# A change to a kernel

A Trainium2 kernel in raw Bass. Each change is traced through the code before it is run; then its result is given, and at the end why.

## The inputs

From the reference program:

~~~python
D_MODEL = 1024
BATCH = 1
SEQ = 1024
DEPTH = 1
PLE_DIM = 256
GRID_W = 64
H_DIFF = 4
DH_DIFF = 64
DV_DIFF = 2 * DH_DIFF
H_NA = 8
DH_NA = 64
WIN_R = 8
WIN_C = 16
N_BUCKETS = 32
MAX_DIST = 128
Q_BLOCK = 128
W_A = H_DIFF * DV_DIFF
W_B = H_NA * DH_NA
D_MIX = W_A + W_B
SPLITS = (
    2 * H_DIFF * DH_DIFF,
    2 * H_DIFF * DH_DIFF,
    W_A,
    W_A,
    W_B,
    W_B,
    W_B,
    W_B,
)
D_IN = sum(SPLITS)
EPS = 1e-6
NEG = -1e30
_first_inputs = first_inputs
_narrow_inputs = first_inputs
DEPTH_2 = 2
SSM_GROUP = 16
N_GROUPS = D_MODEL // SSM_GROUP
SSM_STATE = 64
DT_MIN = 1e-3
DT_MAX = 1e-1
N_HEADS = 8
QK_NOPE = 128
QK_ROPE = 64
V_HEAD = 128
Q_LORA = 384
KV_LORA = 256
ROPE_THETA = 10000.0
SM_SCALE = (QK_NOPE + QK_ROPE) ** -0.5
NEG_INF = -1e30
D_FF = 4 * D_MODEL
N_A_LAYERS = DEPTH_2 // 2
N_B_LAYERS = DEPTH_2 - N_A_LAYERS
DN_ALPHA = (2 * DEPTH_2) ** 0.25
DN_BETA = (8 * DEPTH_2) ** -0.25
LN_EPS = 1e-5
RMS_EPS = 1e-6
_drawn_inputs = setup_inputs
def setup_inputs(seed=0):
    out = dict(first_inputs(seed))
    for name, value in second_inputs(seed + 1).items():
        if name != "x":
            out[name + "_2"] = value
    return out
def setup_inputs(seed=0):
    import zlib
    import numpy as np
    out = dict(_drawn_inputs(seed))
    spreads = {}
    factors = {'ssm_lam_re_2': 8.0,
     'ssm_lam_im_2': 2.829,
     'ssm_log_dt_2': 2.872,
     'ssm_b_re_2': 3.937,
     'ssm_b_im_2': 3.941,
     'ssm_c_re_2': 4.003,
     'ssm_c_im_2': 3.935,
     'kv_norm_g_2': 8.0,
     'q_norm_g_2': 8.0}
    for name, (base, spread) in spreads.items():
        noise = np.random.default_rng([zlib.crc32(name.encode()), seed]).standard_normal(out[name].shape)
        drawn = base * np.exp(spread * noise) if base else spread * noise
        out[name] = __import__('jax').numpy.asarray(drawn.astype(out[name].dtype))
    for name, factor in factors.items():
        out[name] = (out[name] * factor).astype(out[name].dtype)
    return out
~~~

## The kernel

This version passes the check below. Parts that the changes do not touch are left out, as marked.

~~~python
from contextlib import ExitStack
import numpy as np
import concourse.bass as bass
from concourse import mybir
F32 = mybir.dt.float32
F32R = mybir.dt.float32r
I32 = mybir.dt.int32
ALU = mybir.AluOpType
ACT = mybir.ActivationFunctionType
AX_X = mybir.AxisListType.X
P = 128
SEQ = 1024
D = 1024
NT = SEQ // P
KT = D // P
HALF = 512
# ... lines 17 to 20 left out
NEG = -1e30
H_DIFF, DH = 4, 64
H_NA = 8
GRID_W, WIN_R, WIN_C = 64, 8, 16
LAM_INIT = 0.8 - 0.6
PLE = 256
N_GROUPS, GCH, NST = 64, 16, 64
# ... lines 28 to 30 left out
N_HEADS, NOPE, ROPE, VH = 8, 128, 64, 128
# ... lines 32 to 45 left out
class Pair:
    def __init__(self, hi, lo):
        self.hi, self.lo = hi, lo
    def at(self, *idx):
        return Pair(self.hi[idx], self.lo[idx])
def f32(ap):
    return ap.bitcast(F32)
def mm3(nc, out, a, b, start, stop):
    nc.tensor.matmul(out, a.hi, b.hi, start=start, stop=False)
    nc.tensor.matmul(out, a.hi, b.lo, start=False, stop=False)
    return nc.tensor.matmul(out, a.lo, b.hi, start=False, stop=stop)
def stay_awake(nc, chip, bank, count, col=0):
# ... lines 58 to 61 left out
        self.nc, self.ctx, self.count = nc, ctx, 0
        self.ps = ctx.enter_context(nc.psum_tensor("banks", [P, 8, HALF], F32))
        self.held = nc.alloc_semaphore(name="held")
        self.ident = self.at("ident", 206, [P, P])
# ... lines 66 to 68 left out
    def at(self, name, kb, shape, dt=F32):
        self.count += 1
        return self.nc.alloc_sbuf_tensor_at(f"{name}_{self.count}", shape, dt, offset=int(BASE + kb * KB))
# ... lines 72 to 75 left out
def sems(nc, ctx, prefix, names):
    made = [nc.alloc_semaphore(name=f"{prefix}_{n}") for n in names.split()]
    USED.extend(made)
    return made
# ... lines 80 to 86 left out
class RowNorm:
    def __init__(self, nc, chip, tag, gain, shift, x, dst=None, banks=(4, 5, 6, 7)):
        self.nc, self.chip, self.x, self.dst, self.banks = nc, chip, x, dst, banks
# ... lines 90 to 95 left out
        self.landed, self.stat, self.var, self.cen, self.root, self.scaled, self.done = sems(
            nc, None, tag, "landed stat var cen root scaled done")
# ... lines 98 to 102 left out
        for dst, src in zip((self.gtile, self.btile), self.params):
# ... lines 104 to 139 left out
    def bank(self, j, q):
# ... lines 141 to 143 left out
    def turn(self, pe, j):
        pe.wait_ge(self.done, j + 1)
        if j >= 2:
            pe.wait_ge(self.lo, 2 * j - 2)
        for q in range(2):
            for k in range(4):
                last = self.nc.tensor.transpose(self.bank(j, q)[:, k * P:(k + 1) * P],
                                                self.x[:, j, (4 * q + k) * P:(4 * q + k + 1) * P], self.chip.ident[:, :])
            last.then_inc(self.turned, 1)
# ... lines 153 to 165 left out
def token_rows(t, h, j):
    return t[:, bass.ds(h, 1), :].rearrange("p a (r c) -> p (a c) r", r=NT)[:, j * (P // NT):(j + 1) * (P // NT), :]
class Stream:
    def __init__(self, nc, chip, ctx, tag, kb, kt, cols, sources, per=1):
# ... lines 170 to 177 left out
        self.landed, self.hi, self.split = sems(nc, ctx, tag, "landed hi split")
        self.begun = False
    def load(self, eng, n, first=False):
        if not first:
            eng.wait_ge(self.split, n)
        for dst, src in self.sources(self.raw, n):
# ... lines 184 to 196 left out
    def do_split(self, pool, n, b, done=None):
# ... lines 198 to 221 left out
        self.landed, self.hi, self.split = sems(nc, None, tag, "landed hi split")
        self.begun = False
    def load(self, eng, n, first=False):
        if not first:
            eng.wait_ge(self.landed, 16 * self.per * n)
        for dst, src in self.sources(self.raws[n % 2], n):
# ... lines 228 to 244 left out
        self.nc, self.chip, self.io = nc, chip, io
        at = chip.at
# ... lines 247 to 254 left out
        self.at = at("probsT", 120, [P, 2, SEQ])
# ... lines 256 to 275 left out
        self.mx, self.z, self.r, self.rs = (take((2, 2)) for _ in range(4))
# ... lines 277 to 300 left out
def stage_mixers(nc, chip, io, ws, x1, x_rows):
# ... lines 302 to 325 left out
    def pair_rows(cs, k):
        a, b = sorted(c % 3 for c in cs)
        hi = m.win_hi[:, 16 * a + k:16 * b + k + 1:16 * (b - a), :]
        first, last = (Mixers.LOWS[n] - Mixers.LOWS[0] + k for n in (a, b))
        return Pair(hi, m.win_lo[:, first:last + 1:last - first, :])
    def banked(cs, c):
        part = sorted(x % 3 for x in cs).index(c % 3)
# ... lines 333 to 344 left out
        rows = chip.ps[:, 4, :] if UNITS[u][0] == "D" else m.yu[:, 4 * q:4 * q + 4, :].rearrange("p n i -> p (n i)")
# ... lines 346 to 348 left out
    with ExitStack() as ctx:
# ... lines 350 to 352 left out
        (s_load, s_const, s_ident, s_pad, s_rpb, s_wide, s_bst, s_gl, s_gs, s_xg, s_v, s_e, s_cm, s_bv, s_sed, s_lam) = sems(
            nc, ctx, "mxc", "load const ident pad rpb wide bst gl gs xg v e cm bv sed lam")
        (s_xs, s_xe, s_xp, s_xn, s_xt, s_xh, s_xl) = sems(nc, ctx, "mxn", "xs xe xp xn xt xh xl")
        (s_whi, s_split, s_p, s_pe, s_sq, s_red, s_rp, s_qn, s_qt, s_qh, s_ql) = sems(
            nc, ctx, "mxp", "whi split p pe sq red rp qn qt qh ql")
# ... lines 358 to 360 left out
        (s_sig, s_gm, s_gate, s_yt, s_yg, s_yh, s_yl, s_yd, s_back, s_x1, s_nr) = sems(
            nc, ctx, "mxy", "sig gm gate yt yg yh yl yd back x1 nr")
        block = ctx.enter_context(nc.Block())
# ... lines 364 to 565 left out
        def _(pe):
# ... lines 567 to 605 left out
            def scores(g):
# ... lines 607 to 610 left out
                if kind_of(g) == "D":
                    parts = [(h * HALF, HALF, h) for h in range(2)]
                    first = 0
                else:
                    first, n, _ = grid_keys(t)
                    parts = [(0, HALF, 0), (HALF, P, 1)][:1 + (n == 5)]
# ... lines 617 to 771 left out
        def _(act):
# ... lines 773 to 845 left out
            def out_hi(u, q):
# ... lines 847 to 850 left out
                if u < NU - 1:
                    if q == 0 and u:
                        act.wait_ge(s_yd, 32 * u)
                    dst = m.yst.hi[:, :]
                else:
                    dst = m.yt.hi[:, column_block(u), :]
# ... lines 857 to 936 left out
        def _(dve):
# ... lines 938 to 1013 left out
            def evacuate(g):
                dve.wait_ge(s_t, 2 * g + 2)
                dst = m.at[:, g % 2, HALF:SEQ] if kind_of(g) == "D" else m.at[:, 1, 0:HALF]
# ... lines 1017 to 1143 left out
def product_stream(nc, chip, tag, w, raw, order, first, second, third):
# ... lines 1145 to 1148 left out
    both, bufs = [], []
    for part in range(2):
        a, c = (at[part] if isinstance(at, tuple) else at + size * part for at in (first, third))
        low, last = min(a, c), abs(a - c) // size
        span = chip.at(f"{tag}w_span{part}", low, [P, last + 1, KT, CH], F32R)
        both.append(span[:, 0:last + 1:last, :, :].rearrange("p a k n -> p k a n"))
        bufs.append([span[:, (at - low) // size, :, :] for at in (a, c)])
    ws.bufs[0], ws.bufs[2] = (Pair(bufs[0][n], bufs[1][n]) for n in range(2))
    ws.both = Pair(*both)
    return ws
class Ready:
    def __init__(self, loads, splits, first_half, second_half):
        self.loads, self.splits, self.halves = loads, splits, (first_half, second_half)
def wait_all(eng, waits):
    for sem, value in waits:
        eng.wait_ge(sem, value)
class Product:
    CHUNKS = D // CH
# ... lines 1167 to 1173 stand in the diff
        for n in range(1, self.CHUNKS):
            self.ws.load(sp, n)
    def pool(self, pool):
        wait_all(pool, self.ready.splits)
# ... lines 1178 to 1180 left out
    def tile(self, out, n, b, j):
        for k in range(KT):
            last = mm3(self.nc, out, self.rows.at(slice(None), k, slice(j * P, j * P + P)),
                       self.ws.bufs[b].at(slice(None), k, slice(None)), k == 0, k == KT - 1)
        return last
    def step(self, j, k):
        return mm3(self.nc, self.chip.ps[:, j, 0:CH], self.rows.at(slice(None), k, slice(j * P, j * P + P)),
# ... lines 1188 to 1193 left out
        self.begun = j + 1
    def pe(self, pe):
        ps, norm = self.chip.ps, self.norm
        for n in range(2):
            pe.wait_ge(self.ws.split, n + 1)
            for j in range(NT):
                if n:
                    pe.wait_ge(self.added, j + 1)
                elif j % 4 == 0:
                    wait_all(pe, self.ready.halves[j // 4])
# ... lines 1204 to 1229 left out
    def dve(self, dve, between=None):
        def add(u, cols, bank):
            dve.wait_ge(self.mm, u + 1)
            xx = self.x[:, u % NT, cols]
# ... lines 1234 to 1239 stand in the diff
        for j in range(NT):
            add(self.narrow + j, slice(HALF, D), self.chip.ps[:, j % 4, :])
            dve.wait_ge(self.added, self.narrow + j + 1)
# ... lines 1243 to 1255 left out
class S5:
    def __init__(self, chip):
        self.chip = chip
        at = chip.at
# ... lines 1260 to 1274 left out
        self.first = at("p_first", -6, [P, S5_PB, CL, GCH])
# ... lines 1276 to 1280 left out
        self.landed, self.made, kept0, kept1, self.summed, self.k = sems(chip.nc, None, "t5", "landed made kept0 kept1 summed k")
        self.kept = kept0, kept1
    COPIES = 2 * CL
    ORDER = (2, 3, 4, 5, 6, 7, 0, 1)
# ... lines 1285 to 1293 left out
    def in_products(self, pool, i):
        tt, b, dst = self.chip.nc.gpsimd.tensor_tensor, self.ORDER[i], self.early[i % 2]
        rows, shape = slice(b * S5_PB, (b + 1) * S5_PB), [P, S5_PB, CL, GCH]
# ... lines 1297 to 1317 left out
        rows, shape = slice(b * S5_PB, (b + 1) * S5_PB), [P, S5_PB, CL + 1, GCH]
# ... lines 1319 to 1335 left out
def stage_mixer_product(nc, chip, io, ws, yt, x, xt, pt, t, then):
# ... lines 1337 to 1340 left out
    with ExitStack() as ctx:
        s_mm, s_ev, s_tr, s_v, s_e, s_ap, s_bb, s_cc, s_p, s_pn, s_ph, s_pl, s_t, s_hi, s_lo = sems(
# ... lines 1343 to 1347 left out
        block = ctx.enter_context(nc.Block())
# ... lines 1349 to 1352 left out
        def bank(j, h):
# ... lines 1354 to 1385 left out
        def _(pe):
# ... lines 1387 to 1402 left out
            def turn(j):
                if j >= 2:
                    pe.wait_ge(s_lo, 2 * j - 2)
                pe.wait_ge(s_ev, narrow + j + 1)
                for h in range(2):
                    for k in range(4):
                        last = nc.tensor.transpose(bank(j, h)[:, k * P:(k + 1) * P],
                                                   x[:, j, (4 * h + k) * P:(4 * h + k + 1) * P], chip.ident[:, :])
                    last.then_inc(s_t, 1)
# ... lines 1412 to 1489 left out
        def _(dve):
# ... lines 1491 to 1513 left out
            def turn():
                if tiles[0] > narrow + lows[0] + 1 or (tiles[0] == narrow + NT and lows[0] < NT):
                    low_parts()
                elif embedded[0] < 4 and tiles[0] == (12, 13, 15, 16)[embedded[0]]:
                    embedding_low()
                elif tiles[0] < narrow + NT:
                    add()
# ... lines 1521 to 1629 left out
        block = ctx.enter_context(nc.Block())
# ... lines 1631 to 1688 left out
def stage_s5(nc, chip, io, t, x, y, then):
    NB, PB, GB = 8, S5_PB, 8
    n1 = CL + 1
    with ExitStack() as ctx:
# ... lines 1693 to 1702 left out
        pt = [chip.at(f"pt{c}", 134.5 + 2 * c, [P, PB, P]) for c in range(2)]
# ... lines 1704 to 1708 left out
        block = ctx.enter_context(nc.Block())
# ... lines 1710 to 1844 left out
        def _(act):
# ... lines 1846 to 1883 left out
            def gelu(b):
                act.wait_ge(s_y, b + 1)
                for n in range(2):
                    dst = y[:, :, b * P:(b + 1) * P].rearrange("p j (a h c) -> p h a j c", h=2, c=GCH)[:, n]
# ... lines 1888 to 1974 left out
        for dst, src in self.sources(self.ahead, 0):
# ... lines 1976 to 1984 left out
def stage_glu(nc, block, chip, ws, y, yt, gt, then):
    with ExitStack() as ctx:
        s_mm, s_sig, s_pr, s_hi, s_lo, s_t, s_thi, s_tlo = sems(nc, ctx, "glu", "mm sig pr hi lo t thi tlo")
# ... lines 1988 to 2008 left out
        def _(pe):
            def turn(n):
                k, h, bank = quad(n)
                if n >= 4:
                    pe.wait_ge(s_tlo, n - 3)
                for j in range(4):
                    last = nc.tensor.transpose(chip.ps[:, bank, j * P:(j + 1) * P],
                                               y[:, 4 * h + j, k * P:(k + 1) * P], chip.ident[:, :])
                last.then_inc(s_t, 1)
# ... lines 2018 to 2051 left out
        def _(act):
# ... lines 2053 to 2059 left out
            def high_part(i, u):
                act.wait_ge(s_pr, i * 4 + (u + 5))
                nc.scalar.activation(gated(gt.hi, i, u), pr[:, u % 2, :], ACT.Copy).then_inc(s_hi, 1)
# ... lines 2063 to 2077 left out
        def _(dve):
# ... lines 2079 to 2082 left out
            def product(i, u):
# ... lines 2084 to 2086 left out
            def low_part(i, u):
                dve.wait_ge(s_hi, i * 4 + (u + 1))
                nc.vector.tensor_tensor(gated(gt.lo, i, u), pr[:, u % 2, :], f32(gated(gt.hi, i, u)),
                                        ALU.subtract).then_inc(s_lo, 1)
# ... lines 2091 to 2110 left out
        self.landed, self.hi, self.split = sems(nc, None, tag, "landed hi split")
    def load(self, sp, n, b, first=False):
# ... lines 2113 to 2125 left out
class TermWeights:
# ... lines 2127 to 2136 left out
        self.landed, self.hi, self.split = sems(nc, None, tag, "landed hi split")
# ... lines 2138 to 2154 left out
    def high_part(self, act, n, k, used, count):
        if k in self.SUM_OF:
            act.wait_ge(self.split, n * self.STEPS + self.SUM_OF[k])
        else:
            act.wait_ge(self.landed, (n + 1) * 16)
        act.wait_ge(used, count)
        self.nc.scalar.activation(self.terms.hi[:, k, :], self.source(k), ACT.Copy).then_inc(self.hi, 1)
    def low_part(self, pool, n, k):
        pool.wait_ge(self.hi, n * self.TERMS + (k + 1))
        self.nc.gpsimd.tensor_tensor(self.terms.lo[:, k, :], self.source(k), f32(self.terms.hi[:, k, :]),
                                     ALU.subtract).then_inc(self.split, 1)
    def done(self, n, k):
# ... lines 2167 to 2178 left out
def stage_mlp(nc, block, chip, tag, product, w1, w2, xt, x, at1, at2, norm, store=None, latent=None, heads=None):
    first = product.norm
# ... lines 2181 to 2644 left out
class Latents:
    WIDTH = (KV_LORA, Q_LORA)
    BANK = (6, 7, 6, 7, 4, 5, 6, 7)
    def __init__(self, nc, chip, io, rows):
        at = chip.at
        self.nc, self.chip, self.io, self.rows = nc, chip, io, rows
# ... lines 2651 to 2679 left out
        io = self.io
# ... lines 2681 to 2705 left out
        half = [P, NT, ROPE // 2]
# ... lines 2707 to 2757 left out
    def rope(self, dve, j):
# ... lines 2759 to 2769 left out
    def parts(self, t, j):
        return t.rearrange("p k (c j) -> p k c j", j=NT)[:, :, :, j]
    def turn(self, pe, j):
        pe.wait_ge(self.scaled[1], j + 1)
        pe.wait_ge(self.roped, 2 * j + 2)
        if j in (2, 3, 6, 7):
            pe.wait_ge(self.lows, 4 * (j - 1 if j < 6 else j - 3))
        bank = self.chip.ps[:, self.BANK[j], :]
        for k in range(Q_LORA // P):
            self.nc.tensor.transpose(bank[:, k * P:(k + 1) * P], self.c[1][:, j, k * P:(k + 1) * P], self.chip.ident[:, :])
        for h in range(2):
            last = self.nc.tensor.matmul(bank[ROPE * h:ROPE * h + ROPE, 3 * P:4 * P], self.krope[:, j, :],
                                         self.chip.ident[:, :], start=True, stop=True)
        last.then_inc(self.turned, 1)
    def high(self, act, j):
        act.wait_ge(self.turned, j + 1)
        bank = self.chip.ps[:, self.BANK[j], :]
# ... lines 2787 to 2791 left out
    def low(self, dve, j):
        bank, v = self.chip.ps[:, self.BANK[j], :], self.nc.vector
# ... lines 2794 to 2798 left out
        hi, lo = (self.parts(t, j)[:, 0, :] for t in (self.kropet.hi, self.kropet.lo))
# ... lines 2800 to 2836 left out
        for half in range(2):
# ... lines 2838 to 2849 left out
class HeadWeights:
    def __init__(self, nc, chip, io):
# ... lines 2852 to 2857 left out
        self.landed, self.hi, self.split = sems(nc, None, "hw", "landed hi split")
# ... lines 2859 to 2862 left out
        for n, at in enumerate((NOPE + 32, NOPE)):
# ... lines 2864 to 2872 left out
class ValueWeights:
    def __init__(self, nc, chip, io, kb):
        self.nc = nc
        self.wkv = io["kv_w_b_2"].rearrange("(k p) n -> p k n", p=P)
        shape = [P, KV_LORA // P, 2, VH]
        self.w, self.raw = chip.pair("vwp", kb, shape), chip.at("vw", kb + 2, shape)
        self.landed, self.hi, self.split = sems(nc, None, "vw", "landed hi split")
    def load(self, sp, p):
        for n in range(2):
            at = (2 * p + n) * (NOPE + VH) + NOPE
            sp.dma_start(self.raw[:, :, n, :], self.wkv[:, :, at:at + VH]).then_inc(self.landed, 16)
    def do_split(self, pool, p):
        pool.wait_ge(self.landed, p * 32 + 32)
        self.nc.gpsimd.tensor_copy(self.w.hi[:, :, :, :], self.raw[:, :, :, :]).then_inc(self.hi, 1)
        pool.wait_ge(self.hi, p + 1)
        self.nc.gpsimd.tensor_tensor(self.w.lo[:, :, :, :], self.raw[:, :, :, :], f32(self.w.hi[:, :, :, :]),
# ... lines 2889 to 2914 stand in the diff
        values = ValueWeights(nc, chip, io, 124)
        def cols(half):
            return slice(half * HALF, (half + 1) * HALF)
# ... lines 2918 to 2930 stand in the diff
                sp.wait_ge(s_nope, 2 * h)
                heads.load(sp, h)
                if h % 2:
                    sp.wait_ge(s_v, 2 * (h + 1))
                    if h + 1 < N_HEADS:
                        values.load(sp, (h + 1) // 2)
            sp.wait_ge(s_nope, 2 * N_HEADS)
# ... lines 2938 to 2943 stand in the diff
            nc.gpsimd.memset(mask[:, :], 0.0).then_inc(s_mask, 1)
            pool.wait_ge(s_mask, 1)
            nc.gpsimd.affine_select(out=mask[:, :], in_=mask[:, :], compare_op=ALU.is_ge, fill=NEG,
                                    base=0, pattern=[[-1, P]], channel_multiplier=1).then_inc(s_mask, 1)
            values.do_split(pool, 0)
            for h in range(1, N_HEADS):
                heads.do_split(pool, h)
                if h % 2 and h + 1 < N_HEADS:
                    values.do_split(pool, (h + 1) // 2)
# ... lines 2953 to 2959 stand in the diff
                return last
            def keys(h, half):
                pe.wait_ge(heads.split, 2 * h + 1)
                last = project(half, lambda k: wp[0].at(slice(None), k, slice(None)), ckvt, KV, half)
                last.then_inc(s_k, 1)
            def rope(h, half):
                pe.wait_ge(heads.split, 2 * h + 2)
                last = project(4 + half, lambda k: wp[1].at(slice(None), k, slice(NOPE, NOPE + P)), cqt, KQ, half)
                last.then_inc(s_rope, 1)
            def nope(h, half):
                last = project(2 + half, lambda k: wp[1].at(slice(None), k, slice(0, NOPE)), cqt, KQ, half)
                last.then_inc(s_nope, 1)
            def folded(h, half):
                pe.wait_ge(s_parts, 2 * h + half + 1)
                nc.tensor.matmul(chip.ps[:, 4 + half, :], fold[:, :], parts[:, cols(half)], start=True, stop=True).then_inc(s_fd, 1)
            def value_tiles(p, half):
                pe.wait_ge(values.split, p + 1)
                for t in range(4 * half, 4 * half + 4):
                    for k in range(KV):
                        last = mm3(nc, chip.ps[:, VALUE_BANK[t // 2], (t % 2) * 2 * P:(t % 2 + 1) * 2 * P],
                                   ckvt.at(slice(None), k, slice(t * P, t * P + P)), values.at(k), k == 0, k == KV - 1)
                    if t % 2:
                        last.then_inc(s_v, 1)
            def scores(h, t):
                w = (t + 1) * P
                for c0 in range(0, w, HALF):
                    n = min(HALF, w - c0)
                    out = chip.ps[:, 2 * (t % 2) + c0 // HALF, 0:n]
                    own = c0 + n == w
                    mm3(nc, out, qt.at(slice(None), slice(t * P, t * P + P)), kt.at(slice(None), slice(c0, c0 + n)), True, False)
                    nc.tensor.matmul(out, qrt[:, t * P:t * P + P], kropet.hi[:, 0, c0:c0 + n], start=False, stop=False)
                    last = nc.tensor.matmul(out, qrt[:, t * P:t * P + P], kropet.lo[:, 0, c0:c0 + n],
                                            start=False, stop=not own)
# ... lines 2993 to 3001 stand in the diff
            pe.wait_ge(latent.lows, 4 * NT)
            for half in range(2):
                keys(0, half)
            pe.wait_ge(s_round, 2)
# ... lines 3006 to 3020 stand in the diff
                pe.wait_ge(s_rl, 2 * h + 1)
                scores(h, 0)
                scores(h, 1)
                folded(h, 1)
                if h % 2 == 0:
# ... lines 3026 to 3036 stand in the diff
                    if t + 2 in (4, 5):
                        pe.wait_ge(s_vd, 4 * (h // 2) + t + 1)
                    if t + 2 < NT:
                        scores(h, t + 2)
                    elif h + 1 < N_HEADS:
# ... lines 3042 to 3061 stand in the diff
            act.wait_ge(s_mask, 2)
            nc.scalar.activation(mask_r[:, :], mask[:, :], ACT.Copy).then_inc(s_round, 1)
            nc.scalar.activation(ident_r[:, :], chip.ident[:, :], ACT.Copy).then_inc(s_round, 1)
            def key_high(h):
                for half in range(2):
                    act.wait_ge(s_k, 2 * h + half + 1)
                    nc.scalar.activation(kt.hi[:, cols(half)], chip.ps[:, half, :], ACT.Copy).then_inc(s_kh, 1)
            def nope_high(h, half):
                act.wait_ge(s_nope, 2 * h + half + 1)
                nc.scalar.activation(qt.hi[:, cols(half)], chip.ps[:, 2 + half, :], ACT.Copy, scale=SM_SCALE).then_inc(s_qh, 1)
            def rope_high(h, half):
                act.wait_ge(s_fd, 2 * h + half + 1)
                nc.scalar.activation(qrt[:, cols(half)], chip.ps[:, 4 + half, :], ACT.Copy, scale=SM_SCALE).then_inc(s_rh, 1)
            def expo(h, t):
# ... lines 3076 to 3103 stand in the diff
                for half in range(2):
                    dve.wait_ge(s_kh, 2 * h + half + 1)
                    nc.vector.tensor_tensor(kt.lo[:, cols(half)], chip.ps[:, half, :], f32(kt.hi[:, cols(half)]),
                                            ALU.subtract).then_inc(s_kl, 1)
            def rope_parts(h, half):
                dve.wait_ge(s_rope, 2 * h + half + 1)
                if h == 0:
                    dve.wait_ge(latent.wave_out, 4)
                nc.vector.tensor_tensor(parts[:, cols(half)], chip.ps[:, 4 + half, :], turn[half][:, :], ALU.mult).then_inc(s_parts, 1)
            def nope_low(h, half):
                dve.wait_ge(s_qh, 2 * h + half + 1)
                nc.vector.scalar_tensor_tensor(qt.lo[:, cols(half)], chip.ps[:, 2 + half, :], SM_SCALE,
                                               f32(qt.hi[:, cols(half)]), ALU.mult, ALU.subtract).then_inc(s_ql, 1)
            def rope_low(h, half):
# ... lines 3118 to 3177 stand in the diff
        x_rows = io["x"].rearrange("(p j) d -> p j d", j=NT)
        x = chip.at("x1", 64, [P, NT, D])
        ws = product_stream(nc, chip, "wo", io["w_out"], 96, (0, 1, 3, 2), 144, 160, 176)
        yt = stage_mixers(nc, chip, io, ws, x, x_rows)
        xt = chip.pair("x1t", 0, [P, KT, SEQ])
        pt = chip.pair("pt", 104, [P, PLE // P, SEQ])
        t5 = S5(chip)
        ge = embedding_stream(nc, chip, io)
        stage_mixer_product(nc, chip, io, ws, yt, x, xt, pt, t5, ge)
        stage_gated_embedding(nc, chip, io, ge, xt, pt, x, t5)
# ... lines 3188 to 3191 left out
        y5t = chip.pair("y5t", 96, [P, KT, SEQ])
        gt = chip.pair("gt", 0, [P, KT, SEQ])
        so = product_stream(nc, chip, "so", io["ssm_w_out_2"], 168, (0, 1, 2, 3), (176, 160), 184, 144)
        block = ctx.enter_context(nc.Block())
        gated = stage_glu(nc, block, chip, ws, y5, y5t, gt, so)
        def normed(tag, name, layer, **more):
            return RowNorm(nc, chip, tag, io[f"{name}_g_2"][layer], io[f"{name}_b_2"][layer], x, **more)
        ht = chip.pair("h1t", 0, [P, KT, SEQ])
# ... lines 3200 to 3212 stand in the diff
    n = abs(rel)
    edges = (8, 12, 16, 23, 32, 46, 64, 91)
    b = n if n < 8 else 7 + sum(n >= e for e in edges)
    return (16 if rel > 0 else 0) + b
def shape_constants():
    onehot = np.zeros((32, 2048), np.float32)
    for m in range(2 * SEQ - 1):
        onehot[t5_bucket(m - (SEQ - 1)), m] = 1.0
    c = np.arange(GRID_W)
    start = np.clip(c - WIN_C // 2, 0, GRID_W - WIN_C)
    col = np.where((c[None, :] >= start[:, None]) & (c[None, :] < start[:, None] + WIN_C), 0.0, NEG)
    mask = np.tile(col, (2, 1)).astype(np.float32)
    freq = (10000.0 ** (-np.arange(ROPE // 2, dtype=np.float32) / np.float32(ROPE // 2))).astype(np.float32)
    return {"c_onehot": onehot, "c_namask": mask, "c_freq": freq}
# ... lines 3227 to 3232 left out
def kernel(**inputs):
# ... lines 3234 to 3236 left out
    arrays, io = {}, {}
# ... lines 3238 to 3241 left out
        io[name] = nc.dram_tensor(f"in_{name}", a.shape, mybir.dt.from_np(a.dtype), kind="ExternalInput").ap()
# ... lines 3243 to 3246 left out
        io[name] = io[name][0]
    io["p"] = io["p"][0, 0]
    for name in ("q_norm_a", "k_norm_a", "q_norm_b", "k_norm_b"):
        io[name] = io[name].rearrange("a d -> d a")
    for name in ("lam_q1", "lam_k1", "lam_q2", "lam_k2"):
        io[name] = io[name].unsqueeze(0)
# ... lines 3253 to 3255 left out
    io["s_yt"] = nc.dram_tensor("mixed_transposed", (D // P, 2, P, SEQ), F32, kind="Internal").ap()
# ... lines 3257 to 3262 left out
~~~

## The check

Each version is built for the chip and then run in the instruction-level simulator with its race detector on. The run must end, and the outputs must be finite and agree with the reference within bounds. A version can fail by a data race, a semaphore race, a deadlock, NaN or inf, wrong values, a read of memory that it has not written, or a refusal by the build. The simulator fills memory that was never written with NaN and refuses most reads of bytes that still belong to an earlier tile. The race detector takes semaphore waits and drains, with what follows from them, as order. Queue order serves between TensorE's matmuls and transposes, except in the row-tile case below; on another engine it does not order a compute instruction's write after an earlier compute instruction's read, whatever the distance. It also counts as data races, when nothing orders them, two engines on one PSUM bank and 32-partition quadrant, reads included; two matmuls from different row tiles of one tiling mode into one bank and quadrant; and two Pool instructions in which different Q7 cores both read or both write the same 16 partitions, the cores being counted from each operand's start partition. A wait on an engine's compute instruction covers its earlier compute instructions. Most reads of SBUF or PSUM bytes last written under another tensor's name are refused, padding included.

## Change 1, to the kernel above

~~~diff
--- before.py
+++ after.py
@@ -1167,7 +1167,7 @@
     WIDE = 2
     def __init__(self, nc, chip, tag, ws, rows, x, x_scale, norm, ready):
         self.nc, self.chip, self.ws, self.rows, self.x, self.x_scale, self.norm = nc, chip, ws, rows, x, x_scale, norm
-        self.ready, self.begun = ready, 0
+        self.ready, self.begun, self.rows_back = ready, 0, [None] * NT
         self.mm, self.added = sems(nc, None, tag, "mm added")
         self.narrow = (self.CHUNKS - self.WIDE) * NT
     def sync(self, sp):
@@ -1234,6 +1234,8 @@
             self.nc.vector.scalar_tensor_tensor(xx, xx, self.x_scale, bank, ALU.mult, ALU.add).then_inc(self.added, 1)
         for u in range(self.narrow):
             n, j = u // NT, u % NT
+            if n == 0 and self.rows_back[j] is not None:
+                dve.wait_ge(*self.rows_back[j])
             add(u, slice(n * CH, (n + 1) * CH), self.chip.ps[:, j, 0:CH])
             if u == 3 and between is not None:
                 between(dve)
@@ -2889,26 +2891,26 @@
                                      ALU.subtract).then_inc(self.split, 1)
     def at(self, k):
         return Pair(*(t[:, k, :, :].rearrange("p a n -> p (a n)") for t in (self.w.hi, self.w.lo)))
-def stage_attention(nc, block, chip, io, latent, heads, ot, product):
+def stage_attention(nc, block, chip, io, latent, heads, ot, product, x, x_norm):
     KQ, KV = Q_LORA // P, KV_LORA // P
     cqt, kropet, wp = latent.cqt, latent.kropet, heads.w
     with ExitStack() as ctx:
-        (s_k, s_kh, s_kl, s_rope, s_parts, s_nope, s_qh, s_ql, s_fd, s_rh, s_rl, s_v, s_vd, s_sc, s_mx, s_nm, s_ex,
-         s_inv, s_t, s_ta, s_td, s_o, s_rows, s_ot, s_oh, s_ol, s_mask, s_round) = sems(
-            nc, ctx, "at", "k kh kl rope parts nope qh ql fd rh rl v vd sc mx nm ex inv t ta td o rows ot oh ol mask "
-            "round")
+        (s_k, s_kh, s_kl, s_rope, s_parts, s_nope, s_qh, s_ql, s_fd, s_rh, s_rl, s_v, s_vh, s_vd, s_sc, s_mx, s_nm, s_ex,
+         s_inv, s_nr, s_t, s_ta, s_td, s_o, s_oh, s_ol, s_mask, s_round, s_away, s_home, s_home_2) = sems(
+            nc, ctx, "at", "k kh kl rope parts nope qh ql fd rh rl v vh vd sc mx nm ex inv nr t ta td o oh ol mask "
+            "round away home home2")
         ckvt, turn, fold = latent.ckvt, latent.wave, latent.fold
         kt = chip.pair("kt", 16, [P, SEQ])
         qt = chip.pair("qt", 24, [P, SEQ])
         qrt = chip.at("qrt", 32, [P, SEQ], F32R)
-        v = chip.at("v", 36, [P, NT, 2, VH])
+        v = Pair(chip.at("v_hi", 36, [P, NT, 2, VH], F32R), chip.at("v_lo", 52, [P, NT, 2, VH], F32R))
         parts = chip.at("parts", 44, [P, SEQ])
         s = chip.at("s", 44, [P, 2, SEQ])
-        pt = chip.at("pt", 52, [P, 2, SEQ])
+        pt = chip.at("pt", 64, [P, 14, 2, 2 * P], F32R)
+        AWAY, FREE = 7, 3
         mask = chip.at("causal", 60, [P, P])
         mask_r = chip.at("causal_r", 61, [P, P], F32R)
         ident_r = chip.at("ident_r", 61.5, [P, P], F32R)
-        rows = chip.at("rows", 62, [P, 2, VH])
         mx = chip.at("mx", 207.25, [P, 2])
         z = chip.at("z", 207.3125, [P, 2])
         inv = chip.at("inv_z", 207.375, [P, 2])
@@ -2918,13 +2920,37 @@
         def wide(t):
             w = (t + 1) * P
             return chip.ps[:, 2 * (t % 2):2 * (t % 2) + 2, :].rearrange("p a n -> p (a n)")[:, 0:w]
-        def turned_rows(t):
-            return chip.ps[:, 6 + t % 2, P:2 * P].rearrange("p (c r) -> p c r", r=NT)
         VALUE_BANK = (6, 7, 1, 3)
-        def pair_of_tiles(n):
-            return v[:, 2 * n:2 * n + 2, :, :].rearrange("p t a n -> p (t a n)")
+        PAIRS_OF = NT // 2
+        FIRST_BLOCK = (0, 6, 0, 6)
+        PIECES = 12
+        def pieces(t):
+            if t < 4:
+                return [((4, 4, 5, 4)[t], P if t == 1 else 0, 0, t + 1)]
+            return [(5, 0, 0, 4), (4, 0, 4, t + 1)]
+        def piece_at(h, t):
+            return PIECES * h + (t if t < 4 else 2 * t - 4)
+        def piece_bank(piece):
+            bank, col, first, last = piece
+            return chip.ps[:, bank, col:col + (last - first) * P].rearrange("p (b q) -> p b q", q=P)
+        def piece_of(part, t, piece):
+            first = FIRST_BLOCK[t // 2]
+            return pt[:, first + piece[2]:first + piece[3], part, t % 2 * P:t % 2 * P + P]
+        def pair_rows(o, h, p):
+            return o[:, h:h + 1, :].rearrange("p a (r c) -> p (a c) r", r=NT)[:, 2 * p * (P // NT):2 * (p + 1) * (P // NT), :]
+        def pair_bank(p):
+            return chip.ps[:, 6 + p % 2, 0:2 * P]
+        def pair_of_tiles(z, n):
+            return z[:, 2 * n:2 * n + 2, :, :].rearrange("p t a n -> p (t a n)")
+        def ended_pair(h, t):
+            if t == 2:
+                return (h - 1, 3) if h % 2 else None
+            return (h, t // 2 - 2) if t in (4, 6) else None
         @block.sync
         def _(sp):
+            for j in range(AWAY):
+                sp.wait_ge(x_norm.again, j + 1)
+                sp.dma_start(io["s_yt"][j, 0], x[:, j, :]).then_inc(s_away, 16)
             sp.wait_ge(latent.turned, NT)
             values.load(sp, 0)
             for h in range(1, N_HEADS):
@@ -2938,6 +2964,13 @@
             sp.wait_ge(s_k, 2 * N_HEADS)
             sp.wait_ge(s_v, 2 * N_HEADS)
             product.ws.load(sp, 0, first=True)
+            sp.wait_ge(s_away, 16 * AWAY)
+            sp.wait_ge(s_o, PAIRS_OF * N_HEADS - 1)
+            for j in range(FREE):
+                sp.dma_start(x[:, j, :], io["s_yt"][j, 0]).then_inc(s_home, 16)
+            sp.wait_ge(s_o, PAIRS_OF * N_HEADS)
+            for j in range(FREE, AWAY):
+                sp.dma_start(x[:, j, :], io["s_yt"][j, 0]).then_inc(s_home_2, 16)
         @block.gpsimd
         def _(pool):
             pool.wait_ge(latent.made[1], NT)
@@ -2953,7 +2986,6 @@
             product.ws.do_split(pool, 0, 0)
         @block.tensor
         def _(pe):
-            pe.sem_inc(s_ol, NT)
             def project(bank, w, rows_of, parts_of, half):
                 for k in range(parts_of):
                     last = mm3(nc, chip.ps[:, bank, :], w(k), rows_of.at(slice(None), k, cols(half)), k == 0, k == parts_of - 1)
@@ -2993,9 +3025,35 @@
                     if own:
                         last = nc.tensor.matmul(out[:, n - P:n], ident_r[:, :], mask_r[:, :], start=False, stop=True)
                 last.then_inc(s_sc, 1)
-            def turn_rows(h, t):
-                pe.wait_ge(s_rows, h * NT + t + 1)
-                nc.tensor.transpose(chip.ps[:, 6 + t % 2, P:2 * P], rows[:, t % 2, :], chip.ident[:, :]).then_inc(s_ot, 1)
+            def turn(h, t):
+                pe.wait_ge(s_nr, h * NT + t + 1)
+                for n, (bank, col, first, last_block) in enumerate(pieces(t)):
+                    if t == 2:
+                        pe.wait_ge(s_rl, 2 * h + 2)
+                    elif t == 3:
+                        pe.wait_ge(s_td, piece_at(h, 1) + 1)
+                    elif t == 4:
+                        pe.wait_ge(s_td, piece_at(h, 2 + n) + 1)
+                    elif t > 4:
+                        pe.wait_ge(s_td, piece_at(h, t - 1) + n + 1)
+                    for b in range(first, last_block):
+                        at = col + (b - first) * P
+                        last = nc.tensor.transpose(chip.ps[:, bank, at:at + P], s[:, t % 2, b * P:(b + 1) * P],
+                                                   chip.ident[:, :])
+                    last.then_inc(s_t, 1)
+            def pair_values(h, p, part):
+                if part == 0:
+                    pe.wait_ge(s_td, piece_at(h, 2 * p + 1) + len(pieces(2 * p + 1)))
+                    pe.wait_ge(s_vd, PAIRS_OF * (h // 2) + p + 1)
+                    if PAIRS_OF * h + p >= 2:
+                        pe.wait_ge(s_ol, PAIRS_OF * h + p - 1)
+                for b in range((p + 1) * part, (p + 1) * (part + 1)):
+                    q = P if b == 2 * p + 1 else 0
+                    w = Pair(v.hi[:, b, h % 2, :], v.lo[:, b, h % 2, :])
+                    rows = Pair(*(pt[:, FIRST_BLOCK[p] + b, half, q:2 * P] for half in range(2)))
+                    last = mm3(nc, pair_bank(p)[:, q:2 * P], w, rows, b == 0, b == 2 * p + 1)
+                if part:
+                    last.then_inc(s_o, 1)
             pe.wait_ge(latent.key_lows, 2)
             stay_awake(nc, chip, 0, 18)
             pe.wait_ge(latent.key_lows, 4)
@@ -3006,15 +3064,19 @@
             pe.wait_ge(latent.folded, 2)
             pe.wait_ge(latent.wave_out, 4)
             for h in range(N_HEADS):
+                if h:
+                    pe.wait_ge(s_td, PIECES * h)
                 rope(h, 0)
-                if h:
-                    turn_rows(h - 1, NT - 1)
+                if h and h % 2 == 0:
+                    pair_values(h - 1, 3, 0)
+                    pair_values(h - 1, 3, 1)
                 rope(h, 1)
                 nope(h, 0)
                 folded(h, 0)
                 nope(h, 1)
                 if h % 2 == 0:
-                    pe.wait_ge(s_ol, h * NT + NT)
+                    if h:
+                        pe.wait_ge(s_ol, PAIRS_OF * h)
                     value_tiles(h // 2, 0)
                 pe.wait_ge(s_kl, 2 * h + 2)
                 pe.wait_ge(s_ql, 2 * h + 1)
@@ -3026,11 +3088,7 @@
                     pe.wait_ge(s_ql, 2 * h + 2)
                     value_tiles(h // 2, 1)
                 for t in range(NT):
-                    pe.wait_ge(s_ex, h * NT + t + 1)
-                    for n in range(t + 1):
-                        last = nc.tensor.transpose(chip.ps[:, 4 + n // 4, (n % 4) * P:(n % 4 + 1) * P],
-                                                   s[:, t % 2, n * P:(n + 1) * P], chip.ident[:, :])
-                    last.then_inc(s_t, 1)
+                    turn(h, t)
                     if t + 2 == 4:
                         pe.wait_ge(s_ql, 2 * h + 2)
                         pe.wait_ge(s_rl, 2 * h + 2)
@@ -3042,20 +3100,13 @@
                         keys(h + 1, t + 2 - NT)
                     else:
                         product.begin(pe, t + 2 - NT)
-                    if t:
-                        turn_rows(h, t - 1)
-                    if t < 2:
-                        pe.wait_ge(s_vd, 4 * (h // 2) + 2)
-                    pe.wait_ge(s_ol, h * NT + (t + 7))
-                    pe.wait_ge(s_ta, h * NT + t + 1)
-                    if t >= 4:
-                        pe.wait_ge(s_td, h * 4 + t - 3)
-                    for n in range(t + 1):
-                        last = nc.tensor.matmul(chip.ps[:, 6 + t % 2, 0:P], pt[:, t % 2, n * P:(n + 1) * P], v[:, n, h % 2, :],
-                                                start=n == 0, stop=n == t)
-                    last.then_inc(s_o, 1)
+                    if t >= 2:
+                        pair_values(h, t // 2 - 1, t % 2)
+                    elif h % 2:
+                        pair_values(h - 1, 3, t)
             product.begin(pe, 2)
-            turn_rows(N_HEADS - 1, NT - 1)
+            pair_values(N_HEADS - 1, 3, 0)
+            pair_values(N_HEADS - 1, 3, 1)
             product.begin(pe, 3)
         @block.scalar
         def _(act):
@@ -3076,28 +3127,48 @@
                 act.wait_ge(s_nm, h * NT + t + 1)
                 nc.scalar.activation(s[:, t % 2, 0:(t + 1) * P], wide(t), ACT.Exp, bias=mx[:, t % 2:t % 2 + 1],
                                      accum_out=z[:, t % 2:t % 2 + 1]).then_inc(s_ex, 1)
-            def high_part(h, t):
-                act.wait_ge(s_ot, h * NT + t + 1)
-                nc.scalar.activation(token_rows(ot.hi, h, t), turned_rows(t), ACT.Copy).then_inc(s_oh, 1)
+            def turned_high(h, t):
+                if h == 0 and t == 0:
+                    act.wait_ge(s_away, 16 * AWAY)
+                elif t % 2 == 0 and h * PAIRS_OF + t // 2 >= 1:
+                    act.wait_ge(s_o, h * PAIRS_OF + t // 2 - 1)
+                for n, piece in enumerate(pieces(t)):
+                    act.wait_ge(s_t, piece_at(h, t) + n + 1)
+                    nc.scalar.activation(piece_of(0, t, piece), piece_bank(piece), ACT.Copy).then_inc(s_ta, 1)
+            def value_high(p, n):
+                act.wait_ge(s_v, 4 * p + n + 1)
+                nc.scalar.activation(pair_of_tiles(v.hi, n), chip.ps[:, VALUE_BANK[n], :], ACT.Copy).then_inc(s_vh, 1)
+            def pair_high(h, p):
+                act.wait_ge(s_o, h * PAIRS_OF + p + 1)
+                nc.scalar.activation(pair_rows(ot.hi, h, p), pair_bank(p).rearrange("p (c r) -> p c r", r=NT),
+                                     ACT.Copy).then_inc(s_oh, 1)
             key_high(0)
             for h in range(N_HEADS):
+                if h and h % 2 == 0:
+                    pair_high(h - 1, 3)
                 nope_high(h, 0)
                 rope_high(h, 0)
                 nope_high(h, 1)
+                if h % 2 == 0:
+                    value_high(h // 2, 0)
+                    value_high(h // 2, 1)
                 expo(h, 0)
                 expo(h, 1)
                 rope_high(h, 1)
+                if h % 2 == 0:
+                    value_high(h // 2, 2)
+                    value_high(h // 2, 3)
                 for t in range(NT):
-                    w = min(t + 1, 4) * P
-                    act.wait_ge(s_t, h * NT + t + 1)
-                    nc.scalar.activation(pt[:, t % 2, 0:w], chip.ps[:, 4, 0:w], ACT.Copy).then_inc(s_ta, 1)
-                    if t:
-                        high_part(h, t - 1)
+                    turned_high(h, t)
+                    ended = ended_pair(h, t)
+                    if ended is not None:
+                        pair_high(*ended)
                     if t + 2 < NT:
                         expo(h, t + 2)
                 if h + 1 < N_HEADS:
                     key_high(h + 1)
-                high_part(h, NT - 1)
+                pair_high(h, 2)
+            pair_high(N_HEADS - 1, 3)
         @block.vector
         def _(dve):
             def key_low(h):
@@ -3118,60 +3189,69 @@
                 dve.wait_ge(s_rh, 2 * h + half + 1)
                 nc.vector.scalar_tensor_tensor(qrt[ROPE:P, cols(half)], chip.ps[ROPE:P, 4 + half, :], SM_SCALE,
                                                f32(qrt[ROPE:P, cols(half)]), ALU.mult, ALU.subtract).then_inc(s_rl, 1)
-            def value_copy(p, n):
-                dve.wait_ge(s_v, 4 * p + n + 1)
-                nc.vector.tensor_copy(pair_of_tiles(n), chip.ps[:, VALUE_BANK[n], :]).then_inc(s_vd, 1)
+            def value_low(p, n):
+                dve.wait_ge(s_vh, 4 * p + n + 1)
+                nc.vector.tensor_tensor(pair_of_tiles(v.lo, n), chip.ps[:, VALUE_BANK[n], :], f32(pair_of_tiles(v.hi, n)),
+                                        ALU.subtract).then_inc(s_vd, 1)
             def maximum(h, t):
                 dve.wait_ge(s_sc, h * NT + t + 1)
                 nc.vector.reduce_max(mx[:, t % 2:t % 2 + 1], wide(t), axis=mybir.AxisListType.X).then_inc(s_mx, 1)
                 dve.wait_ge(s_mx, h * NT + t + 1)
                 nc.vector.tensor_scalar(mx[:, t % 2:t % 2 + 1], mx[:, t % 2:t % 2 + 1], -1.0, None, ALU.mult).then_inc(s_nm, 1)
             def scaled_rows(h, t):
+                dve.wait_ge(s_ex, h * NT + t + 1)
+                nc.vector.reciprocal(inv[:, t % 2:t % 2 + 1], z[:, t % 2:t % 2 + 1]).then_inc(s_inv, 1)
                 dve.wait_ge(s_inv, h * NT + t + 1)
-                dve.wait_ge(s_o, h * NT + t + 1)
-                nc.vector.tensor_scalar(rows[:, t % 2, :], chip.ps[:, 6 + t % 2, 0:P], inv[:, t % 2:t % 2 + 1], None,
-                                        ALU.mult).then_inc(s_rows, 1)
-            def low_part(h, t):
-                dve.wait_ge(s_oh, h * NT + t + 1)
-                hi, lo = (token_rows(o, h, t) for o in (ot.hi, ot.lo))
-                nc.vector.tensor_tensor(lo, turned_rows(t), f32(hi), ALU.subtract).then_inc(s_ol, 1)
+                rows = s[:, t % 2, 0:(t + 1) * P]
+                nc.vector.tensor_scalar(rows, rows, inv[:, t % 2:t % 2 + 1], None, ALU.mult).then_inc(s_nr, 1)
+            def turned_low(h, t):
+                for n, piece in enumerate(pieces(t)):
+                    dve.wait_ge(s_ta, piece_at(h, t) + n + 1)
+                    nc.vector.tensor_tensor(piece_of(1, t, piece), piece_bank(piece), f32(piece_of(0, t, piece)),
+                                            ALU.subtract).then_inc(s_td, 1)
+            def pair_low(h, p):
+                dve.wait_ge(s_oh, h * PAIRS_OF + p + 1)
+                hi, lo = (pair_rows(o, h, p) for o in (ot.hi, ot.lo))
+                nc.vector.tensor_tensor(lo, pair_bank(p).rearrange("p (c r) -> p c r", r=NT), f32(hi),
+                                        ALU.subtract).then_inc(s_ol, 1)
             key_low(0)
             for h in range(N_HEADS):
                 rope_parts(h, 0)
                 if h:
-                    low_part(h - 1, NT - 1)
+                    pair_low(h - 1, 2)
+                if h and h % 2 == 0:
+                    pair_low(h - 1, 3)
                 rope_parts(h, 1)
                 nope_low(h, 0)
                 rope_low(h, 0)
                 nope_low(h, 1)
                 if h % 2 == 0:
-                    value_copy(h // 2, 0)
-                    value_copy(h // 2, 1)
+                    value_low(h // 2, 0)
+                    value_low(h // 2, 1)
                 maximum(h, 0)
                 maximum(h, 1)
                 if h % 2 == 0:
-                    value_copy(h // 2, 2)
-                    value_copy(h // 2, 3)
+                    value_low(h // 2, 2)
+                    value_low(h // 2, 3)
+                scaled_rows(h, 0)
                 for t in range(NT):
-                    if t:
-                        scaled_rows(h, t - 1)
-                    dve.wait_ge(s_ex, h * NT + t + 1)
-                    nc.vector.reciprocal(inv[:, t % 2:t % 2 + 1], z[:, t % 2:t % 2 + 1]).then_inc(s_inv, 1)
-                    if t >= 4:
-                        dve.wait_ge(s_t, h * NT + t + 1)
-                        nc.vector.tensor_copy(pt[:, t % 2, HALF:(t + 1) * P], chip.ps[:, 5, 0:(t - 3) * P]).then_inc(s_td, 1)
+                    if t + 1 < NT:
+                        scaled_rows(h, t + 1)
+                    turned_low(h, t)
                     if t + 2 < NT:
                         maximum(h, t + 2)
                     if t == 0:
                         rope_low(h, 1)
-                    if t:
-                        low_part(h, t - 1)
-                scaled_rows(h, NT - 1)
+                    ended = ended_pair(h, t)
+                    if ended is not None:
+                        pair_low(*ended)
                 if h + 1 < N_HEADS:
                     key_low(h + 1)
-            low_part(N_HEADS - 1, NT - 1)
-        done = [(s_ol, NT * N_HEADS + NT)]
-        return Ready([(s_o, NT * N_HEADS)], [(s_sc, NT * N_HEADS)], done, done)
+            pair_low(N_HEADS - 1, 2)
+            pair_low(N_HEADS - 1, 3)
+        product.rows_back = [(s_home, 16 * FREE)] * FREE + [(s_home_2, 16 * (AWAY - FREE))] * (AWAY - FREE) + [None]
+        done = [(s_ol, PAIRS_OF * N_HEADS)]
+        return Ready([(s_o, PAIRS_OF * N_HEADS)], [(s_sc, NT * N_HEADS)], done, done)
 def build(nc, io):
     with ExitStack() as ctx:
         chip = Chip(nc, ctx)
@@ -3200,13 +3280,14 @@
         product = Product(nc, chip, "so", so, gt, x, ALPHA, normed("n6", "ln_mix", 0, dst=ht), gated)
         after = chip.pair("h2t", 0, [P, KT, SEQ])
         latent, heads = Latents(nc, chip, io, after), HeadWeights(nc, chip, io)
+        rows_norm = normed("n7", "ln_ffn", 0, dst=after, banks=(0, 1, 4, 5))
         stage_mlp(nc, block, chip, "f1", product, io["w_ff1_2"][0], io["w_ff2_2"][0], ht, x, (96, 104, 120), (136, 144, 160),
-                  normed("n7", "ln_ffn", 0, dst=after, banks=(0, 1, 4, 5)), latent=latent, heads=heads)
+                  rows_norm, latent=latent, heads=heads)
         ot = chip.pair("ot", 96, [P, N_HEADS, SEQ])
         ao = product_stream(nc, chip, "ao", io["attn_w_o_2"], 170, (0, 1, 3, 2), 0, 178, 16)
         ht = chip.pair("h3t", 96, [P, KT, SEQ])
         product = Product(nc, chip, "ao", ao, ot, x, 1.0, normed("n11", "ln_mix", 1, dst=ht), None)
-        product.ready = stage_attention(nc, block, chip, io, latent, heads, ot, product)
+        product.ready = stage_attention(nc, block, chip, io, latent, heads, ot, product, x, rows_norm)
         stage_mlp(nc, block, chip, "f2", product, io["w_ff1_2"][1], io["w_ff2_2"][1], ht, x, (40, 48, 160), (32, 0, 16),
                   normed("n12", "ln_ffn", 1), store=io["out"].rearrange("(p j) d -> p j d", j=NT))
 def t5_bucket(rel):
~~~

### Trace

1. The hunks, in order.
- `Product.__init__`: adds `rows_back`. `Product.dve`: waits on `rows_back[j]` before the first add of tile j.
- `stage_attention` head: new arguments `x`, `x_norm`; new semaphores `s_vh`, `s_nr`, `s_away`, `s_home`, `s_home_2`; `v` becomes an F32R pair at 36 and 52; `pt` moves to 64, shape [P,14,2,256] F32R.
- Helpers `pieces`, `piece_at`, `pair_bank`, `ended_pair`: banks 4, 5 for transposes, banks 6, 7 for pair sums.
- Sync: x tiles 0..6 go to `s_yt` and return.
- PE: drops `sem_inc(s_ol, NT)`; `turn` and `pair_values` replace the old transposes and matmuls.
- ACT: `turned_high`, `value_high`, `pair_high`. DVE: `value_low`, `turned_low`, `pair_low`, in-place `scaled_rows`; new `Ready` counts.
- `build`: passes `x`, `rows_norm`.

2. Space and names. `v.hi` is 8·2·128·4 = 8 KiB, 36..44; `v.lo` 52..60, under `mask` at 60. `pt` is 14·2·256·4 = 28 KiB, 64..92, exactly x tiles 0..6 of 4 KiB (`AWAY = 7`); tile 7 stays, matching the last `None`. `x_norm.again` is not among the printed semaphore names of `RowNorm`; the lines that could define it are left out. Each away DMA waits `again ≥ j+1`; the first `pt` write waits `s_away ≥ 112`, the full count. `s_home` is awaited at 48 and `s_home_2` at 64, both full counts.

3. Return of x. Tiles 0..2 cover blocks 0..5 (2 KiB each), last read by pair (7,2): wait `s_o ≥ 31`. Tiles 3..6 cover blocks 6..13, read by pair (7,3): `s_o ≥ 32`. Every pt write precedes those matmuls through `s_td`. Both waits fit.

4. Unwritten pt bytes? Pair p, block b = 2p: tile 2p writes columns 0..127 and tile 2p+1 columns 128..255. Block 2p+1 exists only for the odd tile, and `q = P if b == 2 * p + 1` reads only that half. The matmul with `b == 0` starts all 256 columns; the last adds onto 128..255. No x bytes are read as `pt`.

5. Counts. Pieces per head 1+1+1+1+2·4 = 12; `piece_at` gives t=4→4, t=7→10. `s_o` order per head is pairs 0,1,2 (t=3,5,7), then 3. `s_oh` order on ACT: (h,0) at t=4, (h,1) at t=6, (h,2) at the end, (h,3) at the next head's start (even) or t=2 (odd). DVE follows the same order. 32 each.

6. pt reuse. `turned_high` at even t waits `s_o ≥ 4h + t//2 − 1`, pair p−2, which owned the same `FIRST_BLOCK`. At h=1,t=0: `s_o ≥ 3`, pair (0,2) on blocks 0..5. At t=2: `s_o ≥ 4`, pair (0,3), issued at PE t=1. Closed; `turned_low` inherits it through `s_ta`.

7. Banks 4, 5 in `turn`. t=0 writes bank 4 columns 0..127 with no `s_td` wait, but `scores(h,0)` waited `s_rl ≥ 2h+1`, the last reader of bank 4. t=1 writes bank 4 columns 128..383; its only wait is `s_nr ≥ 8h+2`. Does that follow the readers of piece 0? DVE order is `scaled_rows(0)`, then at t=0 `scaled_rows(1)`, then `turned_low(0)`. So `s_nr = 8h+2` fires before `turned_low(h,0)`, which reads bank 4 columns 0..127. ACT `turned_high(h,0)` reads the same columns after `s_t ≥ 12h+1` only.

8. What does PE wait on between `turn(h,0)` and `turn(h,1)`? At t=0, `t + 2 == 4` and `t + 2 in (4, 5)` are false; `scores(h, 2)` has no wait inside. For h=0, `t >= 2` and `h % 2` are both false, so nothing follows. `turn(0,1)` then has the branches t==2, t==3, t==4, t>4; none takes t=1. PE therefore writes bank 4 with no order against ACT's read and DVE's read of bank 4. For odd h, `pair_values(h-1,3,0)` waits `s_td ≥ 12h`, `s_vd`, and `s_ol ≥ 4h−2`, all earlier than piece 0 of head h. The Trainium skill, "PSUM — Partial Sum Buffer", states that a different address in the same bank and quadrant still collides, and the check counts two engines on one bank and quadrant as a race. All three accesses span 128 partitions.

9. Could the DVE chain close it indirectly? `scaled_rows(0,1)` waits `s_ex ≥ 2`; ACT issues `expo(0,1)` before the t loop, so before `turned_high(0,0)`. `s_nr = 2` thus covers neither reader. The passing code had the PE wait `s_ta ≥ 8h+t+1` before leaving trip t; that wait went out with the removed block. The pair PE write (tile 1) against ACT read (tile 0) on bank 4 is unordered in head 0.

10. Remaining turns. t=2, bank 5: `s_rl ≥ 2h+2`. t=3, bank 4: `s_td ≥ 12h+2`, pieces 0 and 1. t=4: bank 5 after piece 2, bank 4 after piece 3. t=5: `s_td ≥ 5` then 6, the matching banks. `rope(h,0)` waits `s_td ≥ 12h`. These hold.

11. Scores banks. `scores(h,t+2)` follows `turn(h,t)`, whose `s_nr` follows `s_ex`. Banks 1 and 3 get value tiles after `s_kl ≥ 2h+2` and `s_ql ≥ 2h+2`; wide scores wait `s_vd` 3 and 4. `wide(0)` and `wide(1)` read only banks 0 and 2. Ordered.

12. `s` reuse. `expo(h,t+2)` follows `turned_high(h,t)`, whose `s_t` wait covers PE's reads of `s[:, t%2]`. `z` is rewritten after `s_t`, which follows `s_nr` and the reciprocal. `parts` aliases `s[:,0]`; `rope_parts` waits `s_rope`, after `s_td ≥ 12h`.

13. Banks 6, 7. `pair_values` part 0 waits `s_ol ≥ 4h+p−1`, the last pair in the bank; for (h,0), (h,1) at even h `s_vd ≥ 2h+1`, 2h+2 cover the value tiles in banks 6 and 7. `value_tiles` waits `s_ol ≥ 4h`. v rewrite by ACT follows `s_v`, after pair (h−1,3) in PE order. Hang? At h=1, PE t=0 needs `s_ol ≥ 2`, already given. At t=2 `pair_values(1,0,0)` needs `s_ol ≥ 3`, given at DVE's head start. ACT `pair_high(1,2)` needs `s_o ≥ 7`, PE t=7. At h=2 `pair_values(1,3,0)` needs `s_ol ≥ 6`, from DVE t=6. No cycle appears.

14. Operands: ACT writes F32R in SBUF from PSUM; DVE has one PSUM input each; `pair_rows` gives [P,32,8] against 256 columns viewed `(c r)`. Legal shapes.

15. Weighing. The one fault found is steps 7 to 9: PE's transposes of tile 1 into bank 4 against ACT's and DVE's reads of tile 0 in that bank, with no semaphore between, first at head 0, t=1. The missing order holds on every schedule. The unseen `again` remains an open build matter that the printed lines do not decide. The forecast is a data race as a PSUM bank conflict.

Verdict before the run: it fails with a data race (chance of passing: 5 in 100).

### Result

The version failed with a data race.

~~~text
PsumBankConflict: PSUM bank conflict (core 0): PE WRITE(banks) and the earlier Activation READ(banks) both use PSUM bank 4, partitions 0-31, and nothing orders them: the earlier instruction is Activation instruction #1216 and engine PE is only synchronized with Activation instructions through #1215.
Prior Instruction I-20654 : ACT Activation wait:S[at_t]>=1 out=[dt.float32r@pt_278_18076_set:[[7168, 128], [1, 128]]] in=[dt.float32@banks_set+2048:[[4096, 128], [1, 128]], 0, 1, 0] func=ActivationFunctionType.Copy  update:S[at_ta]++1
Current Instruction I-18401 :  PE Matmult wait:S[at_nr]>=2 out=[dt.float32@banks_set+2176:[[4096, 128], [1, 128]]] in=[dt.float32@ident_1_49_set:[[128, 128], [1, 128]], dt.float32@s_277_18075_set+1024:[[2048, 128], [1, 128]]] start_tensor_calc=True stop_tensor_calc=True is_transpose=True tile_size=(128, 128) tile_position=(0, 0) 
~~~

## Trying a fix

Steps 7 to 9 found this fault: the PE write is tile 1's transpose in `turn(0, 1)`, waiting only on `at_nr` at 2; Activation #1216 is `turned_high(0, 0)` reading bank 4 after `at_t` at 1. The repair tried makes tile 1 wait for piece 0's last reader, the DVE subtraction counted by `s_td`.

~~~diff
--- before.py
+++ after.py
@@ -3029,5 +3029,7 @@
                 pe.wait_ge(s_nr, h * NT + t + 1)
                 for n, (bank, col, first, last_block) in enumerate(pieces(t)):
-                    if t == 2:
+                    if t == 1:
+                        pe.wait_ge(s_td, piece_at(h, 0) + 1)
+                    elif t == 2:
                         pe.wait_ge(s_rl, 2 * h + 2)
                     elif t == 3:
~~~

`s_td` at 12h+1 follows `turned_low(h, 0)`, which follows the ACT copy through `s_ta`, so both bank 4 readers end before tile 1 is transposed. No cycle arises: those readers need `turn(h, 0)` and the first two score tiles, all issued earlier. The other turns already wait for their bank's previous piece, and no count changes. The remaining risk is a second fault hidden behind this one, in x's round trip or in left-out lines. Chance of passing: 82 in 100.

The patched version passed the check.

The run confirms the cause and the count; the patched version was not run on a chip. The wait cures the fault and gives up the overlap of tile 1's transposes with tile 0's bank 4 reads. "The other turns already wait for their bank's previous piece" leaves out the nearer readers at t=0 and t=2: their banks were last read by `rope_low`, and `s_rl` covers it, at 2h+1 before `scores(h, 0)` and at 2h+2 in `turn`. The list of what the readers need is also short: `turned_high(h, 0)` waits for `s_away` at 112 at h=0 and for `s_o` at 4h−1 afterwards, and at even h the value tiles come first on ACT and DVE. The `s_o` count and the value tiles come from PE work issued earlier; `s_away` rests on `x_norm.again`, whose lines are left out, and the run that ended shows that it arrives.

## Why change 1 failed

The rule stands in the Trainium skill, "PSUM — Partial Sum Buffer": two engines may not use one bank and quadrant unordered, even on different columns. Before the change, `pe.wait_ge(s_ta, h * NT + t + 1)` in each trip kept PE off bank 4 until ACT's copy had ended.

By the same skill page a chip would be harmed where the two overlap in time: `PSUM_COLLISION`, status 1004, mostly wrong reads (not run).

The trace in hindsight. Steps 7 to 9 decided it.

Step 7 is false in "after `s_t ≥ 12h+1` only": `turned_high(h, 0)` also waits `s_away` ≥ 112 at h=0 and `s_o` ≥ 4h−1 for h ≥ 1. Neither holds PE back, so the finding stands.

Step 2 rested on left-out lines for `x_norm.again`; the kernel built and reached the simulator, which settles that the name exists. The second unordered reader, DVE's `turned_low(h, 0)` on bank 4, is not in the message. The patched version waits for it directly, and through `s_ta` for ACT's read too.

To carry over. When a change packs two tiles into different columns of one PSUM bank and quadrant, check that the second TensorE write is ordered, by its own wait or through other waits, after the first tile's ScalarE and VectorE reads, or that those reads wait for the second write. List each trip that no branch of an `if`/`elif` wait chain takes, and test what orders it.
